# A change to a kernel

A Trainium2 kernel in raw Bass. Each change is traced through the code before it is run; then its result is given, and at the end why.

## The inputs

From the reference program:

~~~python
D_MODEL = 1024
BATCH = 1
SEQ = 512
DEPTH = 2
MEM_LEN = 256
D_FF = ((8 * D_MODEL // 3 + 255) // 256) * 256
D_MIX = D_MODEL
W_A = 3 * D_MIX // 8
W_B = 3 * D_MIX // 8
W_C = D_MIX - W_A - W_B
RG_BLOCK = 64
RG_HEADS = W_A // RG_BLOCK
RG_CONV_K = 4
RG_C = 8.0
GLA_HEADS = 4
GLA_DV = W_B // GLA_HEADS
GLA_DK = GLA_DV // 2
GLA_RANK = 16
GLA_TAU = 16.0
GLA_CHUNK = 64
CONV_K = 31
CONV_GROUPS = 4
XA_HEADS = 4
XA_HEAD_DIM = D_MODEL // XA_HEADS
ALPHA = (2.0 * DEPTH) ** 0.25
BETA = (8.0 * DEPTH) ** -0.25
EPS = 1e-5
SPLIT_SIZES = (W_A, W_A, GLA_HEADS * GLA_DK, GLA_HEADS * GLA_DK, W_B, W_B, GLA_RANK, 2 * W_C)
N_IN_COLS = 2 * W_A + 2 * GLA_HEADS * GLA_DK + 2 * W_B + GLA_RANK + 2 * W_C
kernel_name = "hybrid_rglru_gla_conformer_deepnorm"
~~~

The reference program's inputs, by name, type and shape:

~~~text
x: float32 [1, 512, 1024]
mem: float32 [1, 256, 1024]
ffn1_w_in: float32 [2, 1024, 5632]
ffn1_w_out: float32 [2, 2816, 1024]
ln1_g: float32 [2, 1024]
ln1_b: float32 [2, 1024]
mix_w_in: float32 [2, 1024, 2448]
rg_conv_w: float32 [2, 4, 384]
rg_conv_b: float32 [2, 384]
rg_w_r: float32 [2, 6, 64, 64]
rg_b_r: float32 [2, 384]
rg_w_i: float32 [2, 6, 64, 64]
rg_b_i: float32 [2, 384]
rg_lambda: float32 [2, 384]
gla_w_gate: float32 [2, 16, 192]
gla_b_gate: float32 [2, 192]
gla_norm_g: float32 [2, 96]
cv_dw_w: float32 [2, 31, 256]
cv_dw_b: float32 [2, 256]
cv_gn_g: float32 [2, 256]
cv_gn_b: float32 [2, 256]
mix_w_out: float32 [2, 1024, 1024]
ln2_g: float32 [2, 1024]
ln2_b: float32 [2, 1024]
xa_w_q: float32 [2, 1024, 1024]
xa_w_kv: float32 [2, 1024, 2048]
xa_w_o: float32 [2, 1024, 1024]
ln3_g: float32 [2, 1024]
ln3_b: float32 [2, 1024]
ffn2_w_in: float32 [2, 1024, 5632]
ffn2_w_out: float32 [2, 2816, 1024]
ln4_g: float32 [2, 1024]
ln4_b: float32 [2, 1024]
~~~

## The kernel

This version passes the check below. Parts that the changes do not touch are left out, as marked.

~~~python
import concourse.bass as bass
from concourse import mybir
from contextlib import ExitStack
F32 = mybir.dt.float32
F32R = mybir.dt.float32r
U32 = mybir.dt.uint32
ALU = mybir.AluOpType
ACT = mybir.ActivationFunctionType
AX = mybir.AxisListType
LAYERS = 2
SEQ = 512
D = 1024
MEM = 256
D_FF = 2816
P = 128
KT = D // P
FT = D_FF // P
TT = SEQ // P
ALPHA = (2.0 * LAYERS) ** 0.25
EPS = 1e-5
W_A, W_B, W_C = 384, 384, 256
AT, CT = W_A // P, W_C // P
RG_K, CONV_K = 4, 31
HEADS, DK, DV, RANK, CHUNK = 4, 48, 96, 16, 64
NCHUNK = SEQ // CHUNK
LR_ROW = DV
DVT = 3
MIXK = AT + HEADS + CT
# ... lines 29 to 47 stand in the diff
    return (layer * SLOTS + s) % SPLIT
HALF = SEQ // 2
HALVES = (slice(0, HALF), slice(HALF, SEQ))
# ... lines 51 to 68 left out
def raw_part(layer, n, k, h=0):
# ... lines 70 to 79 left out
def out_bank(layer, f, m, h=0):
    if norm_of(layer, f):
        return 1 if h else 2 + m % 2
    return 3 if h else m % 2
def x_count(layer, n, k, h=0):
# ... lines 85 to 102 left out
MIX_STEPS = [("xa", 0, 0, None), ("xa", 1, 1, None), ("xa", 2, 0, None),
             ("cg", 0, 1, None), ("ca", 0, 2, None), ("k", 0, 0, ("xa", 2)),
             ("k", 1, 1, ("cg", 0)), ("q", 0, 0, ("k", 0)), ("q", 1, 1, ("k", 1)),
# ... lines 106 to 118 stand in the diff
        return 3
    return HEADS if s - S_MIX in [MIX_SLOT["g", j] for j in range(DVT)] else 1
def raw_count(n):
    return 16 * sum(pieces(i % SLOTS) for i in range(n % RAW, n + 1, RAW))
# ... lines 123 to 126 left out
EV = {e: n + 1 for n, e in enumerate(EVAC)}
MIX_ORDER = [("r", 0), ("r", 1), ("r", 2), ("h", 0), ("h", 1), ("h", 2), ("h", 3),
             ("c", 0), ("c", 1)]
MIXED = [("r", 0), ("r", 1), ("r", 2), ("h", 0), ("h", 1), ("h", 2), ("c", 0), ("c", 1)]
# ... lines 131 to 133 left out
U_SPACE = 1088
SHIFT = U_SPACE + KT * MEM - 6 * SEQ
U_BANK = (6, 7, 4, 5)
def hybrid_decoder(nc, x_in, mem_in, consts_in, vecs_in, mats_in, w_in1, w_out1, w_in2, w_out2,
                   w_mix, w_v, w_mixout, w_kv, w_q, w_o, out):
    ctx = ExitStack()
    with ctx:
        def sb(name, shape, dt=F32):
            return ctx.enter_context(nc.sbuf_tensor(name, shape, dt))
        def sem(name):
            return ctx.enter_context(nc.semaphore(name))
# ... lines 145 to 147 left out
        raw = sb("raw", [P, RAW, UNITS * P])
        w_hi = sb("w_hi", [P, SPLIT, UNITS * P], F32R)
        w_lo = sb("w_lo", [P, SPLIT, UNITS * P], F32R)
        work = sb("work", [P, 4, SEQ])
# ... lines 152 to 160 left out
        with ExitStack() as part:
            h_hi = part.enter_context(nc.sbuf_tensor("h_hi", [P, FT, SEQ], F32R))
            h_lo = part.enter_context(nc.sbuf_tensor("h_lo", [P, FT, SEQ], F32R))
        with ExitStack() as part:
            tmp = part.enter_context(nc.sbuf_tensor("tmp", [P, 2 * FT * SEQ], F32))
        def overlay(name, at, shape):
            with ExitStack() as part:
                part.enter_context(nc.sbuf_tensor("before_" + name, [P, at], F32))
                return part.enter_context(nc.sbuf_tensor(name, shape, F32R))
# ... lines 170 to 185 left out
        region_end = ctx.enter_context(nc.sbuf_tensor("region", [P, 2 * FT * SEQ], F32))
        psum = ctx.enter_context(nc.psum_tensor("psum", [P, 8, SEQ], F32))
        act_hi, act_lo = acts_hi[:, :, 0:SEQ], acts_lo[:, :, 0:SEQ]
        RAW_Z = {0: (acts_hi, acts_lo), 2: (z2_hi, z2_lo), 3: (acts_hi, acts_lo)}
        NORMED = {0: (x0_hi, x0_lo), 1: (act_hi, act_lo), 2: (act_hi, act_lo), 3: (x3_hi, x3_lo)}
# ... lines 191 to 197 left out
        def bank(b, rows=P, cols=SEQ):
            return psum[0:rows, b, 0:cols]
        zsum, zsqsum = work[:, 0, :], work[:, 1, :]
        def zsq(m):
            return work[:, 2 + m % 2, :]
# ... lines 203 to 219 left out
        mem_raw = tmp[:, U_SPACE:U_SPACE + KT * MEM].rearrange("p (k m) -> p k m", k=KT)
# ... lines 221 to 248 left out
        def mixed_tile(k):
            kind, i = MIXED[k]
            return {"r": XC, "c": CC, "h": OO}[kind][i]
        consts_loaded = sem("consts_loaded")
        x_loaded = [sem(f"x_loaded{part}") for part in range(4)]
        vectors_loaded, mem_loaded = sem("vectors_loaded"), sem("mem_loaded")
        raw_loaded = [sem(f"raw_loaded{j}") for j in range(RAW)]
        w_hi_made = sem("w_hi_made")
        slot_split = sem("slot_split")
        slot_multiplied = sem("slot_multiplied")
# ... lines 259 to 261 left out
        gate_silu = sem("gate_silu")
        h_made = sem("h_made")
        h_split = sem("h_split")
# ... lines 265 to 270 left out
        half_done = sem("half_done")
# ... lines 272 to 284 left out
        rg_scanned = sem("rg_scanned")
# ... lines 286 to 317 left out
        def _(sp):
            def begin(layer, s):
                n = layer * SLOTS + s
                if n >= RAW:
                    sp.wait_ge(slot_split, n - RAW + 1)
                return raw[:, n % RAW, 0:slot_width(s)], raw_loaded[n % RAW]
            def rows(dram, n):
                return dram[bass.ds(n, 1)].rearrange("a p n -> (a p) n")
            def by_tile(t):
                return t.rearrange("p (k c) -> p k c", c=P)
            def load(dram, layer, s, i, per_layer):
                to, loaded = begin(layer, s)
                sp.dma_start(to, rows(dram, layer * per_layer + i)).then_inc(loaded, 16)
# ... lines 331 to 336 stand in the diff
                to, loaded = begin(layer, s)
                to, key, low = by_tile(to), by_tile(mix_tile(layer, "k", 0)), by_tile(
                    mix_tile(layer, "g", 0))
                sp.dma_start(to[:, :, 0:DK], key[:, :, 0:DK]).then_inc(loaded, 16)
                sp.dma_start(to[:, :, CHUNK:P], key[:, :, CHUNK:P]).then_inc(loaded, 16)
                sp.dma_start(to[:, :, DK:CHUNK],
                             low[:, :, LR_ROW:LR_ROW + RANK]).then_inc(loaded, 16)
            def head_gates(layer, s, j):
                to, loaded = begin(layer, s)
                for h in range(HEADS):
                    sp.dma_start(by_tile(to)[:, :, h * 32:(h + 1) * 32],
                                 by_tile(mix_tile(layer, "g", h))[:, :, j * 32:(j + 1) * 32]
                                 ).then_inc(loaded, 16)
            def mixed_weights(layer, s, m):
                to, loaded = begin(layer, s)
                src = rows(w_mixout, layer * KT + m)
                sp.dma_start(to[:, 0:AT * P], src[:, 0:AT * P]).then_inc(loaded, 16)
                for h in range(HEADS):
                    sp.dma_start(by_tile(to[h * 32:(h + 1) * 32, AT * P:(AT + DVT) * P]),
                                 src[0:DV, (AT + h) * P:(AT + h + 1) * P].rearrange(
                                     "(j i) c -> i j c", j=DVT)).then_inc(loaded, 16)
                sp.dma_start(to[:, (AT + DVT) * P:MIXT * P],
# ... lines 359 to 373 stand in the diff
                        head_gates(layer, S_MIX + s, i)
                    else:
                        load(w_mix, layer, S_MIX + s, MIX_AT[kind, i], len(MIX_TILES))
                stage(w_kv, layer, S_K, 8, 16)
                for m in range(KT):
                    mixed_weights(layer, S_MIXOUT + m, m)
                stage(w_kv, layer, S_V, 8, 16, 8)
# ... lines 381 to 387 stand in the diff
                    sp.dma_start(out[:, k:k + 2, HALVES[h]],
                                 x[:, k:k + 2, HALVES[h]]).then_inc(out_stored, 16)
            sp.wait_ge(out_stored, 128)
        @block.gpsimd
        def _(pool):
            def split(layer, s):
                n = layer * SLOTS + s
                pool.wait_ge(w_hi_made, n + 1)
                width = slot_width(s)
                nc.gpsimd.tensor_tensor(w_lo[:, n % SPLIT, 0:width], raw[:, n % RAW, 0:width],
                                        w_hi[:, n % SPLIT, 0:width].bitcast(F32),
                                        ALU.subtract).then_inc(slot_split, 1)
            def split_first_x():
                for k in range(KT):
                    pool.wait_ge(x_hi_made, k + 1)
                    nc.gpsimd.tensor_tensor(act_lo[:, k, :], x[:, k, :],
                                            act_hi[:, k, :].bitcast(F32),
# ... lines 405 to 421 left out
            def slots(layer, s0, s1):
                for s in range(s0, s1):
                    split(layer, s)
            for layer in range(0, LAYERS):
# ... lines 426 to 430 left out
                slots(layer, 4 if layer else 2, S_MIX)
                after_norm(layer, S_MIX, layer, 0)
                slots(layer, S_MIX + 4, S_K + 2)
                for k in range(AT):
                    split(layer, S_K + 2 + k)
                    pool.wait_ge(mixed_hi, layer * MIXT + k + 1)
                    nc.gpsimd.tensor_tensor(act_lo[:, k, :], mixed_tile(k),
                                            act_hi[:, k, :].bitcast(F32),
                                            ALU.subtract).then_inc(mixed_split, 1)
                slots(layer, S_K + 2 + AT, S_IN[1])
                after_norm(layer, S_IN[1], layer, 2)
                slots(layer, S_IN[1] + 4, SLOTS)
        @block.tensor
        def _(pe):
# ... lines 445 to 448 left out
            def weight(r, u):
                return w_hi[:, r, u * P:(u + 1) * P], w_lo[:, r, u * P:(u + 1) * P]
            def act(k):
                return act_hi[:, k, :], act_lo[:, k, :]
            def hi_ready(layer, s):
                pe.wait_ge(w_hi_made, layer * SLOTS + s + 1)
            def slot_ready(layer, s):
                pe.wait_ge(slot_split, layer * SLOTS + s + 1)
            def tile_of(layer, s, o, operand, n, start=True, stop=True, hi_arrived=None,
                        lo_arrived=None):
                r = ring(layer, s)
                hi_ready(layer, s)
                for k in range(n):
                    hi = weight(r, k)[0]
                    b_hi, b_lo = operand(k)
                    if hi_arrived:
                        hi_arrived(k)
                    nc.tensor.matmul(o, hi, b_hi, start=start and k == 0, stop=False)
                    if lo_arrived:
                        lo_arrived(k)
                    nc.tensor.matmul(o, hi, b_lo, start=False, stop=False)
                slot_ready(layer, s)
                for k in range(n):
                    last = nc.tensor.matmul(o, weight(r, k)[1], operand(k)[0],
                                            start=False, stop=stop and k == n - 1)
                last.then_inc(slot_multiplied, 1)
            def tokens_of(layer, s, n, outs, a_hi, a_lo, width, k0, summed=None):
                r = ring(layer, s)
                hi_ready(layer, s)
                for u in range(n):
                    for t, o in enumerate(outs):
                        for a in (a_hi, a_lo):
                            nc.tensor.matmul(o, a[:, k0 + u, t * P:(t + 1) * P],
                                             w_hi[:, r, u * width:(u + 1) * width],
                                             start=k0 + u == 0 and a is a_hi, stop=False)
                slot_ready(layer, s)
                for t, o in enumerate(outs):
                    for u in range(n):
                        last = nc.tensor.matmul(o, a_hi[:, k0 + u, t * P:(t + 1) * P],
                                                w_lo[:, r, u * width:(u + 1) * width],
                                                start=False, stop=k0 + u == KT - 1)
                    if summed and t < len(outs) - 1:
                        last.then_inc(summed, 1)
                last.then_inc(slot_multiplied, 1)
            def first_pair(layer, s, n, hi_arrived, lo_arrived, act=act):
                slot_ready(layer, s)
                slot_ready(layer, s + 1)
                for k in range(n):
# ... lines 497 to 503 left out
                    for j in range(2):
                        last = nc.tensor.matmul(bank(j), weight(ring(layer, s + j), k)[0], b_lo,
                                                start=False, stop=k == n - 1)
                        if k == n - 1:
                            last.then_inc(slot_multiplied, 1)
# ... lines 509 to 514 left out
            def raw_pair(layer, s, x_layer, n):
                z_hi, z_lo = RAW_Z[n]
                def half(j, h, between=None):
# ... lines 518 to 532 left out
                slot_ready(layer, s)
                half(0, 0, lambda: stats_rest(x_layer, n, 1))
                half(0, 1).then_inc(slot_multiplied, 1)
                slot_ready(layer, s + 1)
                half(1, 0)
                half(1, 1).then_inc(slot_multiplied, 1)
            def second_pair(layer, s, outs, x_layer, n):
                x_hi, x_lo = NORMED[n]
                def hi_by_hi(h):
                    cols = HALVES[h]
                    for k in range(KT):
                        pe.wait_ge(x_hi_made, x_count(x_layer, n, k // 2 * 2 + 1, h))
                        nc.tensor.matmul(outs[0][:, cols], weight(ring(layer, s), k)[0],
                                         x_hi[:, k, cols], start=h == 0 and k == 0, stop=False)
                def lo_by_hi(h):
                    cols = HALVES[h]
                    for k in range(KT):
                        nc.tensor.matmul(outs[0][:, cols], weight(ring(layer, s), k)[1],
                                         x_hi[:, k, cols], start=False, stop=False)
                def hi_by_lo(h):
                    cols = HALVES[h]
                    for k in range(KT):
                        pe.wait_ge(x_split, x_count(x_layer, n, k // 2 * 2 + 1, h))
                        last = nc.tensor.matmul(outs[0][:, cols], weight(ring(layer, s), k)[0],
# ... lines 557 to 559 left out
                hi_ready(layer, s)
                pe.wait_ge(raw_sums_read, 2 * raw_norm(x_layer, n) + 1)
                for h in range(2):
                    hi_by_hi(h)
                    if h == 0:
                        hi_by_lo(0)
                        slot_ready(layer, s)
                    lo_by_hi(h)
                hi_by_lo(1).then_inc(slot_multiplied, 1)
                tile_of(layer, s + 1, outs[1], lambda k: (x_hi[:, k, :], x_lo[:, k, :]), KT)
            def column_means(o, sources, cols, start, stop):
                for source in sources:
                    last = nc.tensor.matmul(o, average, source[:, cols],
                                            start=start and source is sources[0],
                                            stop=stop and source is sources[-1])
# ... lines 575 to 591 left out
            def ffn(layer, f, n):
                base = layer * (2 * FT) + f * FT
                def pair(i):
                    s = S_IN[f] + 2 * i
                    outs = [bank(hidden_bank(layer, f, i, g)) for g in range(2)]
                    if raw and i == 1:
                        second_pair(layer, s, outs, *raw)
                        return
                    if raw and i == 2:
                        pe.wait_ge(raw_sums_read, 2 * raw_norm(*raw) + 2)
                    elif i >= 2:
                        pe.wait_ge(gate_silu, base + i - 1)
                        pe.wait_ge(h_made, base + i - 1)
                    if raw and not f and i == 3:
                        pe.wait_ge(x_returned, 2 * layer)
                    operand = normed if raw and not f and i == 2 else act
                    for g in range(2):
                        tile_of(layer, s + g, outs[g], operand, KT)
                def normed(k):
                    return x3_hi[:, k, :], x3_lo[:, k, :]
                raw = norm_of(layer, f)
                if raw:
                    raw_pair(layer, S_IN[f], *raw)
                else:
                    first_pair(layer, S_IN[f], KT, *first_x())
# ... lines 617 to 664 stand in the diff
                for m in range(m0, m1):
                    if m >= 2:
                        pe.wait_ge(z_added, z_count(layer, n, m - 2))
                    tile_of(layer, s0 + m, bank(m % 2), act, units)
            def mixer(layer):
                E = layer * EVACS
                def project(kind, i):
                    free = BANK_FREE[kind, i]
                    if free:
                        pe.wait_ge(evac, E + EV[free])
                    if (kind, i) == ("ca", 0):
                        pe.wait_ge(raw_sums_read, 2 * raw_norm(layer, 0) + 2)
                    if (kind, i) == ("ca", 1):
                        pe.wait_ge(xc_ready, layer * AT + AT)
                    if (kind, i) == ("k", 0):
                        pe.wait_ge(x_returned, 2 * layer + 1)
                    tile_of(layer, S_MIX + MIX_SLOT[kind, i], bank(MIX_BANK[kind, i]),
                            normed if (kind, i) == ("ca", 0) else act, KT)
# ... lines 683 to 697 left out
                            bank(6 + g), mats[0:CHUNK, (2 * AT + g) * P:][:, 0:P],
                            KK[0][0:CHUNK, :], start=True, stop=True)
                    last.then_inc(gla_gate_ready, 1)
# ... lines 701 to 710 stand in the diff
                    for t in range(TT):
                        for g in range(2):
                            last = nc.tensor.transpose(
# ... lines 714 to 778 left out
                def memory_key(m):
# ... lines 780 to 785 left out
                    tile_of(layer, S_K + m, bank((m + 1) % 2, P, MEM),
                            lambda k: (mem_hi[:, k, :], mem_lo[:, k, :]), KT)
                raw_pair(layer, S_MIX, layer, 0)
                second_pair(layer, S_MIX + 2, [bank(0), bank(1)], layer, 0)
# ... lines 790 to 836 left out
            def attention(layer):
# ... lines 838 to 912 left out
                first_pair(layer, S_AO, KT, context_arrived,
                           lambda k: pe.wait_ge(ctx_split, layer * KT + k + 1), ctx_operand)
                out_rest(layer, S_AO, 2, KT, ctx_operand, 2, KT - 2)
                def half_hi(m, o, cols):
                    for k in range(KT):
                        w = weight(ring(layer, S_AO + m), k)[0]
                        nc.tensor.matmul(o, w, q_hi[:, k, cols], start=k == 0, stop=False)
                        nc.tensor.matmul(o, w, q_lo[:, k, cols], start=False, stop=False)
                def half_lo(m, o, cols):
                    for k in range(KT):
                        last = nc.tensor.matmul(o, weight(ring(layer, S_AO + m), k)[1],
# ... lines 924 to 927 left out
                for m in range(KT - 2, KT):
                    pe.wait_ge(z_added, z_count(layer, 2, m - 2))
                    hi_ready(layer, S_AO + m)
                    half_hi(m, psum[:, m % 2, a], a)
                    slot_ready(layer, S_AO + m)
                    half_lo(m, psum[:, m % 2, a], a).then_inc(half_done, 1)
# ... lines 934 to 936 left out
                half_lo(KT - 2, psum[:, 2, b], b).then_inc(slot_multiplied, 1)
                stats_first(layer, 2, 1)
                half_hi(KT - 1, psum[:, 3, b], b)
                half_lo(KT - 1, psum[:, 3, b], b).then_inc(slot_multiplied, 1)
# ... lines 941 to 946 left out
        def _(act):
            A = nc.scalar.activation
            def vec(c, rows=P):
                return vecs[0:rows, c:c + 1]
            for part in range(4):
                act.dma_start(x[:, 2 * part:2 * part + 2, :],
                              x_in[:, 2 * part:2 * part + 2, :]).then_inc(x_loaded[part], 16)
            act.dma_start(consts[:, :], consts_in).then_inc(consts_loaded, 16)
# ... lines 955 to 967 stand in the diff
            w_hi_of(1)
# ... lines 969 to 974 stand in the diff
                if m == 0:
                    A(z_hi[:, :, SEQ:ROW],
                      vecs[:, c:c + 2 * KT].rearrange("p (w k) -> p k w", w=2), ACT.Copy)
# ... lines 978 to 999 left out
            def scaled(layer, n, k):
                affine(layer, n, k, slice(0, SEQ))
                act.drain()
                A(act_hi[:, k, :], x[:, k, :], ACT.Copy).then_inc(x_hi_made, 1)
            def scaled_pair(layer, n, h, k):
# ... lines 1005 to 1010 left out
                act.drain()
                A(act_hi[:, k:k + 2, cols], x[:, k:k + 2, cols], ACT.Copy).then_inc(x_hi_made, 2)
# ... lines 1013 to 1029 stand in the diff
                def affines(h, k):
                    affine(layer, n, k, HALVES[h])
                    affine(layer, n, k + 1, HALVES[h])
                def copied(h, k):
                    cols = HALVES[h]
                    A(hi[:, k:k + 2, cols], x[:, k:k + 2, cols], ACT.Copy).then_inc(x_hi_made, 2)
                def sums_of(j):
                    act.wait_ge(slot_multiplied, next_s + j + 1)
                    o = to(j)
                    A(sums[:, 2 * j:2 * j + 2], psum[:, 2 * j + 1, HALF:HALF + 2], ACT.Copy)
                    A(o[:, HALVES[0]], psum[:, 2 * j, HALVES[0]], ACT.Copy)
                    A(o[:, HALVES[1]], psum[:, 2 * j + 1, HALVES[0]],
# ... lines 1042 to 1052 stand in the diff
                copied(0, 0)
                copied(0, 2)
                square_of_mean(layer, n, 1)
                affines(0, 4)
                root(layer, n, 1)
                affines(0, 6)
                act.drain()
                copied(0, 4)
                copied(0, 6)
                for k in range(0, KT, 2):
                    affines(1, k)
                    act.drain()
# ... lines 1065 to 1071 stand in the diff
                silu_table()
            def returned(n, parts):
                for part in parts:
                    back, k = (act_hi, act_lo)[part // 4], part % 4 * 2
                    last = A(back[:, k:k + 2, :], NORMED[n][part // 4][:, k:k + 2, :], ACT.Copy)
                return last
            def ffn(layer, f, n):
                base = layer * (2 * FT) + f * FT
                s0 = layer * SLOTS + S_IN[f]
                raw = norm_of(layer, f)
                for i in range(FT):
                    if raw and i == 0:
# ... lines 1084 to 1089 stand in the diff
                        act.wait_ge(h_made, base + i - 1)
                    if raw and not f and i == 1:
                        act.wait_ge(x_split, x_count(*raw, KT - 1, 1))
                        returned(3, range(0, 4))
                    A(work[:, i % 2, :], bank(hidden_bank(layer, f, i, 0)),
                      ACT.Silu).then_inc(gate_silu, 1)
                    w_hi_of(s0 + 2 * i + 1 + SPLIT)
                    if raw and not f and i == 1:
                        returned(3, range(4, 8)).then_inc(x_returned, 1)
                    if f == 0 and i in (4, 5):
                        decay_rates(layer, i - 4)
# ... lines 1101 to 1114 stand in the diff
                def square_b():
# ... lines 1116 to 1124 stand in the diff
                def l(n):
                    return lam[:, n * AT:(n + 1) * AT]
                if part == 0:
# ... lines 1128 to 1137 left out
            def mixer(layer):
                def read(kind, i):
                    step(layer, S_MIX + MIX_SLOT[kind, i])
                    return bank(MIX_BANK[kind, i])
                def l(n):
                    return lam[:, n * AT:(n + 1) * AT]
                def rg_sigmoids(t):
                    for g, (dst, c) in enumerate(((RR, V_BR), (II, V_BI))):
# ... lines 1146 to 1170 left out
                def memory_key(m):
                    step(layer, S_K + m)
                    A(k_st[:, m, :], bank((m + 1) % 2, P, MEM), ACT.Copy).then_inc(kv_read, 1)
                def hi(k):
                    kind, i = MIXED[k]
                    if kind == "r":
                        act.wait_ge(rg_mixed, layer * AT + i + 1)
                    if kind == "h":
# ... lines 1179 to 1184 stand in the diff
                A(CC[0], read("cg", 0), ACT.Sigmoid).then_inc(evac, 1)
                returned(0, range(6, 8)).then_inc(x_returned, 1)
                step(layer, S_MIX + MIX_SLOT["ca", 0])
                rg_sigmoids(0)
                rg_sigmoids(1)
                A(KK[0], read("k", 0), ACT.Copy).then_inc(evac, 1)
# ... lines 1191 to 1197 left out
                A(KK[1], read("k", 1), ACT.Copy).then_inc(evac, 1)
# ... lines 1199 to 1208 left out
                A(QQ[0], read("q", 0), ACT.Copy).then_inc(evac, 1)
                for t in range(AT):
                    A(RR[t], TH[t], ACT.Sqrt).then_inc(rg_factors, 1)
                for g in range(2):
                    act.wait_ge(gla_cum, layer * 2 + g + 1)
                    A(EB[g], bank(6 + g), ACT.Exp, scale=1 / 16)
                    A(KI[g], bank(6 + g), ACT.Exp, scale=-1 / 16)
                    if g:
                        A(QQ[1], read("q", 1), ACT.Copy).then_inc(evac, 1)
# ... lines 1218 to 1228 stand in the diff
                A(GG[1], read("g", 1), ACT.Silu).then_inc(evac, 1)
                act.wait_ge(gla_qk, layer * 2 + 2)
                A(GG[2], read("g", 2), ACT.Silu).then_inc(evac, 1)
                act.wait_ge(score_ready, layer * 2 + 2)
                act.wait_ge(mem_loaded, layer * 16 + 16)
                A(mem_hi, mem_raw, ACT.Copy).then_inc(mem_hi_made, 1)
                act.wait_ge(rg_scanned, layer * AT + AT)
# ... lines 1236 to 1265 left out
                for m in range(KT):
                    step(layer, S_MIXOUT + m)
                    square(layer, 1, m, m, slice(0, SEQ))
            def attention(layer):
                step(layer, S_V)
                step(layer, S_V + 1)
                square_of_mean(layer, 1, 0)
                root(layer, 1, 0)
                for k in range(KT):
                    if k in (0, 1, 3, 5):
                        step(layer, S_V + 2 + (k + 1) // 2)
                    scaled(layer, 1, k)
                    if k == 4:
                        for m in range(2):
                            A(v_st[:, m, 0:SEQ], bank(V_BANK[0] + m), ACT.Copy).then_inc(kv_read, 1)
                step(layer, S_V + 6)
                act.wait_ge(v_summed, layer * 2 + 2)
                A(v_st[:, 0, SEQ:], bank(V_BANK[1]), ACT.Copy).then_inc(kv_read, 1)
                step(layer, S_V + 7)
                A(v_st[:, 1, SEQ:], bank(V_BANK[1] + 1), ACT.Copy).then_inc(kv_read, 1)
                act.wait_ge(kv_split, layer * 2 + 2)
                def q_tile(m):
                    step(layer, S_Q + m)
                    A(q_hi[:, m, :], bank(m % 2), ACT.Copy).then_inc(q_hi_made, 1)
# ... lines 1290 to 1300 left out
                def turned(h):
# ... lines 1302 to 1304 left out
                    A(pT_hi[:, :, :], psum[:, 4:6, :], ACT.Copy).then_inc(pT_hi_made, 1)
                def context(h):
                    for e in range(2):
                        act.wait_ge(ctx_ready, layer * KT + 2 * h + e + 1)
                        A(q_hi[:, 2 * h + e, :], bank(6 + e), ACT.Copy).then_inc(ctx_hi_made, 1)
# ... lines 1310 to 1331 left out
                def square_b():
# ... lines 1333 to 1358 left out
        def _(dve):
# ... lines 1360 to 1371 left out
            def done(layer, s):
                dve.wait_ge(slot_multiplied, layer * SLOTS + s + 1)
# ... lines 1374 to 1384 left out
            def residual(layer, n, s0, per_tile, alpha, between=None, at=lambda m: m % 2):
                dve.drain()
                V.memset(work[:, 0:2, :], 0.0)
                if later(layer, n):
                    dve.wait_ge(vectors_loaded, (layer + 1) * VECTOR_LOADS * 16)
                for m in range(WHOLE[n]):
                    if between and m in between:
                        between[m]()
                    done(layer, s0 + (m + 1) * per_tile - 1)
                    V.scalar_tensor_tensor(x[:, m, :], x[:, m, :], alpha, bank(at(m)), ALU.mult,
                                           ALU.add).then_inc(z_added, 1)
                    if m == KT - 1:
                        return
                    dve.drain()
                    V.tensor_tensor(zsum, zsum, x[:, m, :], ALU.add)
                    dve.wait_ge(z_squared, z_count(layer, n, m))
                    V.tensor_tensor(zsqsum, zsqsum, zsq(m), ALU.add).then_inc(z_summed, 1)
                    if later(layer, n):
                        raw_lo(layer, n, m, 0, slice(0, SEQ))
# ... lines 1404 to 1462 left out
            def normed_sums(layer, n, j, to):
                dve.wait_ge(raw_sums_read, 2 * raw_norm(layer, n) + j + 1)
                t = to.rearrange("p (h s) -> p h s", h=2)
# ... lines 1466 to 1472 left out
            def ffn(layer, f, n):
                base = layer * (2 * FT) + f * FT
                raw = norm_of(layer, f)
                if raw:
                    normed_sums(*raw, 0, work[:, 0, :]).then_inc(raw_normed, 1)
                    normed_sums(*raw, 1, work[:, 3, :])
                    dve.drain()
                for i in range(FT):
                    h, hi, lo = work[:, 2 + i % 2, :], h_hi[:, i, :], h_lo[:, i, :]
                    done(layer, S_IN[f] + 2 * i + 1)
                    dve.wait_ge(gate_silu, base + i + 1)
                    if raw and i == 0:
                        V.scalar_tensor_tensor(h, work[:, 3, :], sums[:, 3:4], work[:, 0, :],
                                               ALU.add, ALU.mult).then_inc(h_made, 1)
                    else:
                        V.tensor_tensor(h, work[:, i % 2, :], bank(hidden_bank(layer, f, i, 1)),
                                        ALU.mult).then_inc(h_made, 1)
                    dve.drain()
                    V.tensor_copy(hi, h)
                    dve.drain()
# ... lines 1493 to 1504 stand in the diff
                def l(n):
                    return lam[:, n * AT:(n + 1) * AT]
# ... lines 1507 to 1529 left out
            def mixer(layer):
# ... lines 1531 to 1546 left out
                def gated_input(t):
                    done(layer, S_MIX + MIX_SLOT["ca", t])
# ... lines 1549 to 1564 left out
                def scanned(t):
# ... lines 1566 to 1573 left out
                    V.tensor_tensor_scan(XC[t], TH[t], RR[t], 0.0, ALU.mult,
                                         ALU.add).then_inc(rg_scanned, 1)
# ... lines 1576 to 1650 left out
                for t in range(2):
                    to = xa_pad[:, t, RG_K - 1:]
# ... lines 1653 to 1703 left out
            def attention(layer):
# ... lines 1705 to 1758 left out
                for m in range(KT - 2, KT):
                    dve.wait_ge(half_done, layer * HALF_TILES + HALF_BASE[2] + m - KT + 3)
# ... lines 1761 to 1771 left out
def kernel(**inputs):
# ... lines 1773 to 1776 left out
    L = LAYERS
# ... lines 1778 to 1804 left out
    w_v = np.ascontiguousarray(v.reshape(L, 2, 4, P, W_B).transpose(0, 1, 3, 2, 4)).reshape(
# ... lines 1806 to 1808 left out
    for n, (kind, i) in enumerate(MIX_ORDER):
        rows, at = {"r": (P, i * P), "h": (DV, W_A + i * DV), "c": (P, W_A + W_B + i * P)}[kind]
# ... lines 1811 to 1867 left out
~~~

## The check

Each version is built for the chip and then run in the instruction-level simulator with its race detector on. The run must end, and the outputs must be finite and agree with the reference within bounds. A version can fail by a data race, a semaphore race, a deadlock, NaN or inf, wrong values, a read of memory that it has not written, or a refusal by the build. The simulator fills memory that was never written with NaN and refuses most reads of bytes that still belong to an earlier tile.

## Change 1, to the kernel above

~~~diff
--- before.py
+++ after.py
@@ -29,19 +29,28 @@
 MIXT = AT + DVT + CT
 XH, XD = 4, 256
 XSCALE = XD ** -0.5
-UNITS = 12
-RAW, SPLIT = 4, 2
-S_IN = (0, 119)
-S_OUT = (44, 163)
-S_MIX, S_K, S_MIXOUT, S_V, S_Q, S_AO = 60, 79, 87, 95, 103, 111
-SLOTS = 179
-V_SLOT = 11
-MIX_SLOTS, MEM_SLOT = 19, 16
+UNITS = 8
+RAW, SPLIT = 4, 4
+OUT_UNITS = (0, 8, 15, 22)
+OUT_SLOTS = len(OUT_UNITS) - 1
+V_SLOT, V_SLOTS = 11, 4
+MIX_SLOTS = 17 + V_SLOTS
+S_IN = (0, 44 + KT * OUT_SLOTS + MIX_SLOTS + 40)
+S_OUT = (S_IN[0] + 44, S_IN[1] + 44)
+S_MIX = S_OUT[0] + KT * OUT_SLOTS
+S_K = S_MIX + MIX_SLOTS
+S_MIXOUT, S_V, S_Q, S_AO = S_K + 8, S_K + 16, S_K + 24, S_K + 32
+SLOTS = S_OUT[1] + KT * OUT_SLOTS
+def out_part(s):
+    if S_OUT[0] <= s < S_MIX:
+        return (s - S_OUT[0]) % OUT_SLOTS
+    return (s - S_OUT[1]) % OUT_SLOTS if s >= S_OUT[1] else None
 def slot_width(s):
-    if S_OUT[0] <= s < S_MIX or s >= S_OUT[1]:
-        return FT // 2 * P
-    if S_MIX + V_SLOT <= s < S_MIX + V_SLOT + 2:
-        return 4 * W_B
+    r = out_part(s)
+    if r is not None:
+        return (OUT_UNITS[r + 1] - OUT_UNITS[r]) * P
+    if S_MIX + V_SLOT <= s < S_MIX + V_SLOT + V_SLOTS:
+        return KT // V_SLOTS * W_B
     return KT * P
 TOTAL = LAYERS * SLOTS
 def ring(layer, s):
@@ -106,13 +115,15 @@
              ("cg", 1, 0, ("q", 0)), ("ca", 1, 3, None), ("g", 0, 1, ("q", 1)),
              ("g", 1, 0, ("cg", 1)), ("g", 2, 1, ("g", 0)), ("ya", 0, 0, ("g", 1)),
              ("ya", 1, 1, ("g", 2)), ("ya", 2, 0, ("ya", 0))]
-MIX_SLOT = {(k, i): n if n < V_SLOT else n + 2 for n, (k, i, _, _) in enumerate(MIX_STEPS)}
+MIX_SLOT = {(k, i): n if n < V_SLOT else n + V_SLOTS for n, (k, i, _, _) in enumerate(MIX_STEPS)}
 MIX_BANK = {(k, i): b for k, i, b, _ in MIX_STEPS}
 BANK_FREE = {(k, i): w for k, i, _, w in MIX_STEPS}
 MIX_TILES = [(k, i, None, None) for k, n in (("xa", 3), ("ya", 3), ("k", 2), ("q", 2), ("g", 4),
                                              ("ca", 2), ("cg", 2)) for i in range(n)]
 MIX_AT = {(k, i): n for n, (k, i, _, _) in enumerate(MIX_TILES)}
 def pieces(s):
+    if out_part(s) == 1:
+        return 2
     if S_MIXOUT <= s < S_V:
         return 2 + HEADS
     if s - S_MIX == MIX_SLOT["k", 0]:
@@ -331,6 +342,19 @@
             def stage(dram, layer, s0, n, per_layer=None, first=0):
                 for i in range(n):
                     load(dram, layer, s0 + i, first + i, per_layer or n)
+            def hidden_weights(dram, layer, s0):
+                half = FT // 2
+                for m in range(KT):
+                    for r in range(OUT_SLOTS):
+                        to, loaded = begin(layer, s0 + OUT_SLOTS * m + r)
+                        u0, u1 = OUT_UNITS[r:r + 2]
+                        for p in range(2):
+                            a, b = max(u0, p * half), min(u1, (p + 1) * half)
+                            if a < b:
+                                sp.dma_start(to[:, (a - u0) * P:(b - u0) * P],
+                                             rows(dram, (layer * KT + m) * 2 + p)[
+                                                 :, (a - p * half) * P:(b - p * half) * P]
+                                             ).then_inc(loaded, 16)
             def mix_tile(layer, kind, i):
                 return rows(w_mix, layer * len(MIX_TILES) + MIX_AT[kind, i])
             def first_keys(layer, s):
@@ -359,15 +383,15 @@
                              src[:, (AT + HEADS) * P:MIXK * P]).then_inc(loaded, 16)
             for layer in range(0, LAYERS):
                 stage(w_in1, layer, S_IN[0], 44)
-                stage(w_out1, layer, S_OUT[0], 16)
+                hidden_weights(w_out1, layer, S_OUT[0])
                 for s in range(MIX_SLOTS):
-                    if V_SLOT <= s < V_SLOT + 2:
-                        load(w_v, layer, S_MIX + s, s - V_SLOT, 2)
+                    if V_SLOT <= s < V_SLOT + V_SLOTS:
+                        to, loaded = begin(layer, S_MIX + s)
+                        v, width = s - V_SLOT, slot_width(S_MIX + s)
+                        sp.dma_start(to, rows(w_v, layer * 2 + v // 2)[
+                            :, v % 2 * width:(v % 2 + 1) * width]).then_inc(loaded, 16)
                         continue
-                    if s == MEM_SLOT:
-                        sp.wait_ge(rg_scanned, layer * AT + AT)
-                        sp.dma_start(mem_raw, mem_in).then_inc(mem_loaded, 16)
-                    kind, i = MIX_STEPS[s if s < V_SLOT else s - 2][0:2]
+                    kind, i = MIX_STEPS[s if s < V_SLOT else s - V_SLOTS][0:2]
                     if (kind, i) == ("k", 0):
                         first_keys(layer, S_MIX + s)
                     elif kind == "g":
@@ -381,7 +405,7 @@
                 stage(w_q, layer, S_Q, 8)
                 stage(w_o, layer, S_AO, 8)
                 stage(w_in2, layer, S_IN[1], 44)
-                stage(w_out2, layer, S_OUT[1], 16)
+                hidden_weights(w_out2, layer, S_OUT[1])
             for h in range(2):
                 for k in range(0, KT, 2):
                     sp.wait_ge(x_finished, h * KT + k + 2)
@@ -617,48 +641,52 @@
                 for i in range(1, FT):
                     pair(i)
                 def hidden(r):
-                    return lambda u: (h_hi[:, FT // 2 * r + u, :], h_lo[:, FT // 2 * r + u, :])
+                    return lambda u: (h_hi[:, OUT_UNITS[r] + u, :], h_lo[:, OUT_UNITS[r] + u, :])
                 for m in range(KT - 1):
+                    if m == 0:
+                        pe.wait_ge(gate_silu, base + FT - 1)
+                        pe.wait_ge(h_made, base + FT - 1)
                     if m >= 2:
                         pe.wait_ge(z_added, z_count(layer, n, m - 2))
-                    for r in range(2):
-                        pe.wait_ge(h_split, base + (r + 1) * FT // 2)
-                        tile_of(layer, S_OUT[f] + 2 * m + r, bank(out_bank(layer, f, m)),
-                                hidden(r), FT // 2,
-                                r == 0, r == 1)
-                def hi_passes(r, u0, u1, o, cols):
-                    for u in range(u0, u1):
-                        w, v = weight(ring(layer, s + r), u)[0], FT // 2 * r + u
+                    for r in range(OUT_SLOTS):
+                        pe.wait_ge(h_split, base + OUT_UNITS[r + 1])
+                        tile_of(layer, S_OUT[f] + OUT_SLOTS * m + r, bank(out_bank(layer, f, m)),
+                                hidden(r), OUT_UNITS[r + 1] - OUT_UNITS[r],
+                                r == 0, r == OUT_SLOTS - 1)
+                def units(r):
+                    return OUT_UNITS[r + 1] - OUT_UNITS[r]
+                def hi_passes(r, o, cols):
+                    for u in range(units(r)):
+                        w, v = weight(ring(layer, s + r), u)[0], OUT_UNITS[r] + u
                         nc.tensor.matmul(o, w, h_hi[:, v, cols], start=v == 0, stop=False)
                         nc.tensor.matmul(o, w, h_lo[:, v, cols], start=False, stop=False)
                 def lo_passes(r, o, cols):
-                    for u in range(FT // 2):
-                        v = FT // 2 * r + u
+                    for u in range(units(r)):
+                        v = OUT_UNITS[r] + u
                         last = nc.tensor.matmul(o, weight(ring(layer, s + r), u)[1], h_hi[:, v, cols],
                                                 start=False, stop=v == FT - 1)
                     return last
                 m = KT - 1
-                s = S_OUT[f] + 2 * m
+                s = S_OUT[f] + OUT_SLOTS * m
                 a, b = HALVES
                 pe.wait_ge(z_added, z_count(layer, n, m - 2))
                 o = psum[:, out_bank(layer, f, m), a]
-                hi_ready(layer, s)
-                hi_passes(0, 0, FT // 2, o, a)
-                slot_ready(layer, s)
-                lo_passes(0, o, a)
-                hi_ready(layer, s + 1)
-                hi_passes(1, 0, FT // 2, o, a)
-                slot_ready(layer, s + 1)
-                lo_passes(1, o, a).then_inc(half_done, 1)
+                for r in range(OUT_SLOTS):
+                    hi_ready(layer, s + r)
+                    hi_passes(r, o, a)
+                    slot_ready(layer, s + r)
+                    last = lo_passes(r, o, a)
+                last.then_inc(half_done, 1)
                 o = psum[:, out_bank(layer, f, m, 1), b]
-                hi_passes(0, 0, 4, o, b)
+                hi_passes(0, o, b)
+                lo_passes(0, o, b).then_inc(slot_multiplied, 1)
                 stats_first(layer, n, 0)
                 stats_rest(layer, n, 0)
-                hi_passes(0, 4, FT // 2, o, b)
-                lo_passes(0, o, b).then_inc(slot_multiplied, 1)
-                hi_passes(1, 0, FT // 2, o, b)
+                hi_passes(1, o, b)
+                lo_passes(1, o, b).then_inc(slot_multiplied, 1)
+                hi_passes(2, o, b)
                 stats_first(layer, n, 1)
-                lo_passes(1, o, b).then_inc(slot_multiplied, 1)
+                lo_passes(2, o, b).then_inc(slot_multiplied, 1)
                 if layer == LAYERS - 1 and f == 1:
                     stats_rest(layer, n, 1)
             def out_rest(layer, s0, n, units, act, m0, m1):
@@ -701,10 +729,10 @@
                 def values():
                     pe.wait_ge(rg_gate_read, layer * 6 + 6)
                     pe.wait_ge(gla_exp, layer * 2 + 2)
-                    for s in range(2):
-                        tokens_of(layer, S_MIX + V_SLOT + s, 4,
+                    for s in range(V_SLOTS):
+                        tokens_of(layer, S_MIX + V_SLOT + s, KT // V_SLOTS,
                                   [bank(4 + t, P, W_B) for t in range(TT)],
-                                  act_hi, act_lo, W_B, s * 4)
+                                  act_hi, act_lo, W_B, s * (KT // V_SLOTS))
                 def turned_keys():
                     pe.wait_ge(evac, E + EV["v", 3])
                     pe.wait_ge(gla_qk, layer * 2 + 2)
@@ -955,13 +983,14 @@
             act.wait_ge(eps_set, 1)
             A(small[:, 46:47], small[:, 47:48], ACT.Silu)
             def w_hi_of(n):
+                if n >= TOTAL:
+                    return
                 if n >= SPLIT:
                     act.wait_ge(slot_multiplied, n - SPLIT + 1)
-                if n < TOTAL:
-                    act.wait_ge(raw_loaded[n % RAW], raw_count(n))
-                    width = slot_width(n % SLOTS)
-                    A(w_hi[:, n % SPLIT, 0:width], raw[:, n % RAW, 0:width],
-                      ACT.Copy).then_inc(w_hi_made, 1)
+                act.wait_ge(raw_loaded[n % RAW], raw_count(n))
+                width = slot_width(n % SLOTS)
+                A(w_hi[:, n % SPLIT, 0:width], raw[:, n % RAW, 0:width],
+                  ACT.Copy).then_inc(w_hi_made, 1)
             def step(layer, s):
                 w_hi_of(layer * SLOTS + s + SPLIT)
             w_hi_of(0)
@@ -969,6 +998,8 @@
             for k in range(KT):
                 act.wait_ge(x_loaded[k // 2], 16)
                 A(act_hi[:, k, :], x[:, k, :], ACT.Copy).then_inc(x_hi_made, 1)
+            w_hi_of(2)
+            w_hi_of(3)
             def raw_hi(layer, n, m, cols):
                 c = V_LN + 16 * n
                 z_hi = RAW_Z[n][0]
@@ -1013,17 +1044,19 @@
             def scaled_by_halves(layer, n, next_s, square_b):
                 square_of_mean(layer, n, 0)
                 root(layer, n, 0)
-                w_hi_of(next_s)
+                if n != 2:
+                    w_hi_of(next_s + 1)
                 scaled_pair(layer, n, 0, 0)
                 scaled_pair(layer, n, 0, 2)
                 square_b()
-                w_hi_of(next_s + 1)
+                w_hi_of(next_s + 2)
                 square_of_mean(layer, n, 1)
                 scaled_pair(layer, n, 0, 4)
                 root(layer, n, 1)
                 scaled_pair(layer, n, 0, 6)
                 for k in range(0, KT, 2):
                     scaled_pair(layer, n, 1, k)
+                w_hi_of(next_s + 3)
                 silu_table()
             def scaled_later(layer, n, next_s, square_b, to):
                 hi = NORMED[n][0]
@@ -1042,11 +1075,12 @@
                       ACT.Copy).then_inc(raw_sums_read, 1)
                 square_of_mean(layer, n, 0)
                 root(layer, n, 0)
-                w_hi_of(next_s)
+                if n != 2:
+                    w_hi_of(next_s + 1)
                 affines(0, 0)
                 affines(0, 2)
                 square_b()
-                w_hi_of(next_s + 1)
+                w_hi_of(next_s + 2)
                 if n != 2:
                     act.wait_ge(slot_multiplied, next_s)
                 act.drain()
@@ -1065,7 +1099,6 @@
                     copied(1, k)
                     if k == 0:
                         sums_of(0)
-                        w_hi_of(next_s + 2)
                     if k == 4:
                         w_hi_of(next_s + 3)
                 sums_of(1)
@@ -1084,6 +1117,8 @@
                         act.wait_ge(raw_normed, raw_norm(*raw) + 1)
                         A(work[:, 0, :], work[:, 0, :], ACT.Silu,
                           bias=sums[:, 1:2]).then_inc(gate_silu, 1)
+                        for r in range(2):
+                            w_hi_of(s0 + r + SPLIT)
                         continue
                     w_hi_of(s0 + 2 * i + SPLIT)
                     if i >= 2:
@@ -1101,14 +1136,14 @@
                 root_table()
                 s0 = layer * SLOTS + S_OUT[f]
                 for m in range(KT - 1):
-                    for r in range(2):
-                        w_hi_of(s0 + 2 * m + r + SPLIT)
+                    for r in range(OUT_SLOTS):
+                        w_hi_of(s0 + OUT_SLOTS * m + r + SPLIT)
                     square(layer, n, m, m, slice(0, SEQ))
                     if later(layer, n):
                         raw_hi(layer, n, m, slice(0, SEQ))
                 square(layer, n, KT - 1, KT - 1, HALVES[0])
                 if not later(layer, n):
-                    scaled_by_halves(layer, n, s0 + 16,
+                    scaled_by_halves(layer, n, s0 + KT * OUT_SLOTS,
                                      lambda: square(layer, n, KT - 1, KT, HALVES[1]))
                     return
                 raw_hi(layer, n, KT - 1, HALVES[0])
@@ -1116,9 +1151,9 @@
                     square(layer, n, KT - 1, KT, HALVES[1])
                     raw_hi(layer, n, KT - 1, HALVES[1])
                 if f:
-                    scaled_later(layer, n, s0 + 16, square_b, lambda j: work[:, 3 * j, :])
+                    scaled_later(layer, n, s0 + KT * OUT_SLOTS, square_b, lambda j: work[:, 3 * j, :])
                 else:
-                    scaled_later(layer, n, s0 + 16, square_b,
+                    scaled_later(layer, n, s0 + KT * OUT_SLOTS, square_b,
                                  lambda j: xa_pad[:, j, RG_K - 1:])
             def decay_rates(layer, part):
                 lm = vecs[:, V_LAM:V_LAM + AT]
@@ -1179,6 +1214,8 @@
                         act.wait_ge(head_mixed, layer * DVT + i + 1)
                     A(act_hi[:, k, :], mixed_tile(k), ACT.Copy).then_inc(mixed_hi, 1)
                 act.wait_ge(x_split, x_count(layer, 0, KT - 1, 1))
+                for s in range(2):
+                    step(layer, S_MIX + s)
                 returned(0, range(0, 4))
                 A(xa_pad[:, 2, RG_K - 1:], read("xa", 2), ACT.Copy).then_inc(evac, 1)
                 returned(0, range(4, 6))
@@ -1218,11 +1255,13 @@
                     A(GP[g], GP[g], ACT.Exp, scale=1 / 16).then_inc(gla_exp, 1)
                 A(CC[1], read("cg", 1), ACT.Sigmoid).then_inc(evac, 1)
                 step(layer, S_MIX + MIX_SLOT["ca", 1])
-                for s in range(2):
+                for s in range(V_SLOTS):
                     step(layer, S_MIX + V_SLOT + s)
                 for t in range(TT):
                     A(v_tok[:, t, :], bank(4 + t, P, W_B), ACT.Copy).then_inc(evac, 1)
                 A(GG[0], read("g", 0), ACT.Silu).then_inc(evac, 1)
+                act.wait_ge(rg_scanned, layer * AT + AT)
+                act.dma_start(mem_raw, mem_in).then_inc(mem_loaded, 16)
                 act.wait_ge(ktok_ready, layer + 1)
                 A(k_tok[:, :, :].rearrange("p t e -> p (t e)"),
                   psum[:, 6:8, :].rearrange("p b s -> p (b s)"), ACT.Copy).then_inc(ktok_read, 1)
@@ -1493,12 +1532,12 @@
                     V.tensor_tensor(lo, h, hi.bitcast(F32), ALU.subtract).then_inc(h_split, 1)
                     if f == 0 and i == 5:
                         decay_rates(layer)
-                residual(layer, n, S_OUT[f], 2, 2 * ALPHA, at=lambda m: out_bank(layer, f, m))
+                residual(layer, n, S_OUT[f], OUT_SLOTS, 2 * ALPHA, at=lambda m: out_bank(layer, f, m))
                 m = KT - 1
                 dve.wait_ge(half_done, layer * HALF_TILES + HALF_BASE[n] + 1)
                 half_added(m, out_bank(layer, f, m), HALVES[0], 2 * ALPHA)
                 def added_b():
-                    done(layer, S_OUT[f] + 2 * KT - 1)
+                    done(layer, S_OUT[f] + OUT_SLOTS * KT - 1)
                     half_added(m, out_bank(layer, f, m, 1), HALVES[1], 2 * ALPHA)
                 norm_by_halves(layer, n, 4 * EPS, added_b)
             def decay_rates(layer):
~~~

### Trace

1. Hunks in order.
- Constants: UNITS 12→8, SPLIT 2→4, three slots per output tile, four V slots, new `out_part` and `slot_width`.
- `MIX_SLOT`, `pieces`: new slot offsets and DMA counts on `raw_loaded`.
- SP: `hidden_weights`, four quarter loads of `w_v`; the mem DMA and its `rg_scanned` wait leave SP.
- PE ffn: three-part output tiles, a new `gate_silu`/`h_made` wait, a reworked last tile. PE `values`: four slots.
- ACT: `w_hi_of` returns early past TOTAL; moved `w_hi_of` calls; extra steps in ffn and mixer; mem DMA issued here.
- DVE: `residual` and `added_b` count three slots per tile.

2. Constants. S_OUT[0]=44, S_MIX=68, MIX_SLOTS=21, S_K=89, S_MIXOUT=97, S_V=105, S_Q=113, S_AO=121, S_IN[1]=44+24+21+40=129, S_OUT[1]=173, SLOTS=197, TOTAL=394. S_AO+8=129 agrees with S_IN[1]. Space per partition before: 4·12·512 + 2·(2·12·512) = 49152 bytes. After: 4·8·512 + 2·(4·8·512) = 49152, so there is no growth. Widths: 1024, 1024, 896, 896 and V 2·384=768, all within 8·128=1024.

3. DMA counts. For r=0, units 0..8 lie in p=0: one DMA. For r=1, units 8..15 split as 8..11 and 11..15: two. For r=2, 15..22 lie in p=1: one. `if out_part(s) == 1: return 2` matches. The row index `(layer * KT + m) * 2 + p` equals the old layer·16+i. At r=1, p=1, source columns start at (11-11)·P=0 and destination columns at 3·P; the p=0 piece fills 0..3. V quarter v reads half v//2, columns v%2·768, so units 2v and 2v+1, matching `k0 = s * 2`. Start falls only at k0+u=0, stop at 7.

4. Is every w_hi slot made once and in order? Start: 0,1,2,3. Layer 0 ffn: 2i+4 and 2i+5 give 4..47. Output loop: 44+3m+r+4 gives 48..68 for m=0..6. `scaled_later` with n=0 and next_s=68 gives 69, 70, 71. Mixer: the added `step(layer, S_MIX + s)` gives 72, 73; then xa2 gives 74. Four V steps (slots 79..82) give 83..86, and g0 at slot 83 gives 87. For n=2 the old version made next_s=S_AO+8 itself, so attention steps six S_AO tiles; those now reach 121+5+4=130=next_s+1, which is why `if n != 2` skips it. Then 131 and 132. The raw ffn at i=0 adds s0+4 and s0+5, and i=1 starts at s0+6. Last layer: m=6, r=2 gives 197+173+18+2+4=394, which returns. No gap or repeat appears.

5. Can these waits deadlock near the norm? `w_hi_of(69)` needs slot_multiplied 66, that is slot 65. PE increments slot 65 in `lo_passes(0, o, b)` before `stats_first(layer, n, 0)`, so ACT reaching root is enough. `w_hi_of(70)` needs slot 66, after `square_b`, whose input needs slot 67 done. `w_hi_of(71)` needs slot 67. With n=2, 131 needs S_AO+6 and 132 needs S_AO+7, both finished by then. The last tile holds 65, 66, 67 in the ring and 68 takes the fourth place, freed by slot 64. Nothing circular.

6. Raw ring: does w_hi_of(n) now wait on a load that cannot start? Load n needs split of n-4, and the wait on multiplied slot n-4 already implies `slot_ready` for it. SP no longer waits on anything else between loads. In the Pool's mixed section, splits need w_hi values that now exist earlier. This closes by `sp.wait_ge(slot_split, n - RAW + 1)`.

7. A deeper ring weakens ordering that PE got for free from `hi_ready`. Output tile 0: w_hi 44 used to be made at i=21, after pair 20's silu; it is now made at i=20, before it. The added waits for base+21 on `gate_silu` and `h_made` cover both readers of pair 20's banks. Tile 1 follows `h_split` at base+22.

8. `raw_pair` at slot 68: its readiness no longer implies ACT passed root. Does it overwrite bank 0, 1 or 3 too soon? PE's earlier `stats_rest(layer, n, 0)` needs the final tile's half-a square, after DVE read tile 6 and half a. Bank 3 holds half b in this case; `half(1, 1)` follows `stats_rest(..., 1)`, which needs half b added and squared. ACT's half-0 root precedes `square_b`. `second_pair` and ca0 wait on `raw_sums_read` explicitly.

9. Other bank reuse. Mixer projections use `BANK_FREE`. Mixout over the memory keys: the key 7 read was never implied by step order (the step precedes it), so whatever wait covers bank 0 also covers the earlier key 6 read; that wait is in left-out lines. For q, slot S_Q+1 is made by step S_V+5 at k=5, after the k==4 copies. The V_BANK numbers and PE waits are not printed. Output projection: head 3 scores consume q tile 7 first.

10. Last output tile: half a runs r=0..2 with start at v=0 and stop at v=21. Half b gives slots 65, 66, 67 one increment each, in order. Its `hi_passes(0)` restarts at v=0 in another bank. DVE waits slot 44+24-1=67. The stats groups sit between passes of an open group, as before, in banks of their own as far as printed.

11. Mem DMA on ACT. The guard `rg_scanned` is the one SP used, so overlap with scan data stays ordered; the read waits `mem_loaded` at 16 per layer. An SBUF load from ACT is a legal HWDGE transfer by the Trainium skill's DMA page. Deadlock? Before, ACT's g1 step needed slot 16, whose load sat behind `rg_scanned`, so ACT was already gated immediately after the k_tok copy. Now it is gated immediately before. A DVE wait on `ktok_read`, direct or through PE, ahead of the third scan would close a cycle; that DVE order is left out. The scan's printed inputs, TH, RR and `rg_factors`, come earlier on ACT.

12. Removed waits past TOTAL: old calls only held ACT for slots 393 and below. `square` reads x, which DVE writes after those slots, and halves wait for stats. No printed reader loses its guard.

13. Weighing: numbering, DMA counts, flags and space all agree. The riskiest new access is output tile 0 over pair 20's banks, closed by `pe.wait_ge(h_made, base + FT - 1)` and its `gate_silu` partner. Residual risk is a bank reuse in left-out lines, or the earlier `rg_scanned` wait. The forecast is a pass.

Verdict before the run: it passes the check (chance of passing: 77 in 100).

### Result

The version passed the check. It also gave the right result on a Trainium2 chip.

## Why change 1 passed

A near version deadlocked:

~~~text
DeadlockException: Deadlock detected!
simulate(): machine quiescent with 6 timeline(s) still parked — deadlock:
  Core 0: PE waits for ACT, ACT waits for PE.
  Core 0: PE is stuck at I-6196 (EventSemaphore, just before kernel.py:569): w_hi_made (Sem111) is 131 and must be >= 132. ACT I-15334 (Activation, kernel.py:992) would add 1, but comes 1 instruction after I-15333, where ACT is stuck; 252 more instructions would add to it.
[cut]
~~~

From that version to this one:

~~~diff
--- before.py
+++ after.py
@@ -1118,4 +1118,6 @@
                         A(work[:, 0, :], work[:, 0, :], ACT.Silu,
                           bias=sums[:, 1:2]).then_inc(gate_silu, 1)
+                        for r in range(2):
+                            w_hi_of(s0 + r + SPLIT)
                         continue
                     w_hi_of(s0 + 2 * i + SPLIT)
@@ -1213,4 +1215,6 @@
                     A(act_hi[:, k, :], mixed_tile(k), ACT.Copy).then_inc(mixed_hi, 1)
                 act.wait_ge(x_split, x_count(layer, 0, KT - 1, 1))
+                for s in range(2):
+                    step(layer, S_MIX + s)
                 returned(0, range(0, 4))
                 A(xa_pad[:, 2, RG_K - 1:], read("xa", 2), ACT.Copy).then_inc(evac, 1)
~~~

`w_hi_made` is only a count: `pe.wait_ge(w_hi_made, layer * SLOTS + s + 1)` stands for a particular slot only if ACT makes every slot once, in order. That rule comes from the code. With `SPLIT` at 4, the mixer's first printed step, for `xa` 2, makes slot 74, and `ffn` at i=1 starts at s0+6. The norm before each ends at next_s+3, that is 71 and 132. The two added loops make 72 and 73, and 133 and 134.

The near version lacks both loops. In layer 0 it has skipped 72 and 73 when it reaches the second ffn. After slot 132, 133 slots should be made, but the count is 131, as the message says. PE wants 132, for slot 131 = S_IN[1]+2, likely at `hi_ready(layer, s)` in `second_pair`. ACT's next call is `w_hi_of(135)`, which waits for `slot_multiplied` 132, the product of slot 131. Each waits for the other; the message names PE and ACT but not ACT's semaphore.

The mixer loop restores the count to 133. The ffn loop keeps slots 133 and 134 from being skipped. Their own waits need slots 129 and 130, which `raw_pair` multiplies earlier. The near version with only one loop restored: not run.

The trace in hindsight. The forecast was right. Step 4 decided it: it lists 72, 73 from the mixer loop and s0+4, s0+5 from the ffn loop, and finds no gap, exactly what separates the two versions. Step 5 recounts correctly.

Step 12 is false in "old calls only held ACT for slots 393 and below": the old `TOTAL` was 2·179 = 358, so its last slot was 357. Its conclusion is unaffected.

Steps 9 and 11 left doubts on bank reuse in left-out lines and on DVE's order around `ktok_read`; steps 7 and 8 also leaned on bank maps or waits not fully printed. The pass shows no race or deadlock in the simulated run, and the chip run separately gave the right result.

To carry over. When a ring fed by one counting semaphore is deepened, list every producer call by index across each hand-over between phases. A skipped slot leaves the count short and, as here, can surface much later as a deadlock.
